# Half-by-half RMS norm with its temporaries in PSUM, a shortened final norm, an earlier spill of x, and a retimed modulation dot-product schedule

A Trainium2 kernel in raw Bass, reviewed for correctness before it was run.

## The reference

~~~python
import math
import jax, jax.numpy as jnp
from jax import lax
import numpy as np
D_MODEL = 1024
BATCH = 1
SEQ = 512
DEPTH = 2
GRID_W = 64
CTX_LEN = 256
N_HEADS = 8
QK_NOPE = 64
QK_ROPE = 32
V_HEAD = 64
Q_LORA = 384
KV_LORA = 256
W_ATTN_IN = Q_LORA + KV_LORA + QK_ROPE
ATTN_SCALE = 1.0 / math.sqrt(QK_NOPE + QK_ROPE)
Q_BLOCK = 128
ROPE_THETA = 10000.0
FOURIER_GROUPS = 6
FOURIER_GROUP_W = 64
W_FOURIER = FOURIER_GROUPS * FOURIER_GROUP_W
SSM_GROUP_W = 16
SSM_GROUPS = 24
SSM_STATE = 64
W_SSM = SSM_GROUPS * SSM_GROUP_W
W_IN = W_ATTN_IN + W_FOURIER + W_SSM
N_BRANCH = 3
D_FF = 4 * D_MODEL
EPS = 1e-6
kernel_name = "hybrid_mla_fnet_s5_prefix_block"
def rms_norm(x, g):
    xf = x.astype(jnp.float32)
    y = xf * lax.rsqrt(jnp.mean(xf * xf, axis=-1, keepdims=True) + EPS)
    return (y * g.astype(jnp.float32)).astype(x.dtype)
def axial_rope_angles(n_tokens):
    rows = n_tokens // GRID_W
    r_ix, c_ix = jnp.meshgrid(jnp.arange(rows, dtype=jnp.float32),
                              jnp.arange(GRID_W, dtype=jnp.float32), indexing="ij")
    r_ix, c_ix = r_ix.reshape(-1), c_ix.reshape(-1)
    half = QK_ROPE // 2
    inv = ROPE_THETA ** (-jnp.arange(0, half, 2, dtype=jnp.float32) / half)
    ang = jnp.concatenate([r_ix[:, None] * inv, c_ix[:, None] * inv], axis=-1)
    return jnp.cos(ang), jnp.sin(ang)
def apply_rope(x, cos, sin):
    h = QK_ROPE // 2
    x1, x2 = x[..., :h], x[..., h:]
    cos, sin = cos.astype(x.dtype), sin.astype(x.dtype)
    return jnp.concatenate([x1 * cos - x2 * sin, x2 * cos + x1 * sin], axis=-1)
def mla_q(z_a, q_norm, w_uq):
    bsz, n, _ = z_a.shape
    q = (rms_norm(z_a[..., :Q_LORA], q_norm) @ w_uq).reshape(bsz, n, N_HEADS, QK_NOPE + QK_ROPE)
    return q[..., :QK_NOPE], q[..., QK_NOPE:]
def mla_kv(z_a, kv_norm, w_ukv):
    bsz, n, _ = z_a.shape
    c_kv = rms_norm(z_a[..., Q_LORA:Q_LORA + KV_LORA], kv_norm)
    kv = (c_kv @ w_ukv).reshape(bsz, n, N_HEADS, QK_NOPE + V_HEAD)
    k_rope = z_a[..., Q_LORA + KV_LORA:]
    return kv[..., :QK_NOPE], kv[..., QK_NOPE:], k_rope
def attend(q_nope, q_rope, k_nope, k_rope, v):
    s = jnp.einsum('bqhd,bkhd->bhqk', q_nope, k_nope, preferred_element_type=jnp.float32)
    s = s + jnp.einsum('bqhr,bkr->bhqk', q_rope, k_rope, preferred_element_type=jnp.float32)
    p = jax.nn.softmax(s * ATTN_SCALE, axis=-1).astype(v.dtype)
    return jnp.einsum('bhqk,bkhd->bqhd', p, v)
def latent_attention(q_nope, q_rope, k_nope, k_rope, v):
    bsz, n, h, _ = q_nope.shape
    nb = n // Q_BLOCK
    qn = q_nope.reshape(bsz, nb, Q_BLOCK, h, QK_NOPE).transpose(1, 0, 2, 3, 4)
    qr = q_rope.reshape(bsz, nb, Q_BLOCK, h, QK_ROPE).transpose(1, 0, 2, 3, 4)
    o = lax.map(lambda a: attend(a[0], a[1], k_nope, k_rope, v), (qn, qr))
    return o.transpose(1, 0, 2, 3, 4).reshape(bsz, n, h * V_HEAD)
def fourier_mix(z):
    bsz, n, _ = z.shape
    u = z.astype(jnp.float32).reshape(bsz, n, FOURIER_GROUPS, FOURIER_GROUP_W)
    y = jnp.fft.fftn(u, axes=(1, 3), norm="ortho").real
    return y.reshape(bsz, n, W_FOURIER).astype(z.dtype)
def s5_discretize(a_re, a_im, log_step, b_re, b_im):
    a = lax.complex(a_re.astype(jnp.float32), a_im.astype(jnp.float32))
    dt = jnp.exp(log_step.astype(jnp.float32))[..., None]
    a_bar = jnp.exp(dt * a)
    b = lax.complex(b_re.astype(jnp.float32), b_im.astype(jnp.float32))
    b_bar = ((a_bar - 1.0) / a)[..., None] * b
    return a_bar, b_bar
def _ssm_combine(left, right):
    a_l, b_l = left
    a_r, b_r = right
    return a_l * a_r, a_r * b_l + b_r
def ssm_scan(a_bar, bu, init, reverse):
    if init is not None:
        idx = -1 if reverse else 0
        bu = bu.at[:, idx].add(a_bar * init)
    a = jnp.broadcast_to(a_bar, (1,) + bu.shape[1:])
    _, s = lax.associative_scan(_ssm_combine, (a, bu), reverse=reverse, axis=1)
    return s
def s5_states(z, a_bar, b_bar, init_f, init_b):
    bsz, n, _ = z.shape
    u = z.astype(jnp.float32).reshape(bsz, n, SSM_GROUPS, SSM_GROUP_W)
    s_f = ssm_scan(a_bar[0], jnp.einsum('blgp,gnp->blgn', u, b_bar[0]), init_f, reverse=False)
    s_b = ssm_scan(a_bar[1], jnp.einsum('blgp,gnp->blgn', u, b_bar[1]), init_b, reverse=True)
    return s_f, s_b
def s5_readout(z, s_f, s_b, c_re, c_im, d, w_glu, b_glu):
    bsz, n, _ = z.shape
    cmat = lax.complex(c_re.astype(jnp.float32), c_im.astype(jnp.float32))
    y = (jnp.einsum('blgn,gpn->blgp', s_f, cmat[0]) + jnp.einsum('blgn,gpn->blgp', s_b, cmat[1])).real
    y = y.reshape(bsz, n, W_SSM) + d.astype(jnp.float32) * z.astype(jnp.float32)
    y = jax.nn.gelu(y).astype(z.dtype)
    return y * jax.nn.sigmoid(y @ w_glu + b_glu)
def merge_branches(h, o_attn, o_f, o_s, lp):
    g = jax.nn.sigmoid(h @ lp["w_gate"] + lp["b_gate"])
    g_a, g_f, g_s = jnp.split(g, N_BRANCH, axis=-1)
    m = (g_a * (o_attn @ lp["w_br_attn"]) + g_f * (o_f @ lp["w_br_fourier"])
         + g_s * (o_s @ lp["w_br_ssm"]))
    return m @ lp["w_out"]
def sq_relu_mlp(h, lp):
    return jnp.square(jax.nn.relu(h @ lp["w_mlp1"])) @ lp["w_mlp2"]
def hybrid_layer(x, xc, ada_lat, ada_ctx, lp, update_ctx):
    bsz, n, _ = x.shape
    sh1, sc1, g1, sh2, sc2, g2 = jnp.split(ada_lat[:, None, :], 6, axis=-1)
    csh1, csc1, cg1, csh2, csc2, cg2 = jnp.split(ada_ctx, 6)
    h = rms_norm(x, lp["ln1"]) * (1.0 + sc1) + sh1
    hc = rms_norm(xc, lp["ln1"]) * (1.0 + csc1) + csh1
    w_in = lp["w_in"]
    f0, s0 = W_ATTN_IN, W_ATTN_IN + W_FOURIER
    z = h @ w_in
    za, zf, zs = z[..., :f0], z[..., f0:s0], z[..., s0:]
    zca = hc @ w_in[:, :f0]
    zcs = hc @ w_in[:, s0:]
    cos, sin = axial_rope_angles(n)
    qn, qr = mla_q(za, lp["q_norm"], lp["w_uq"])
    qr = apply_rope(qr, cos[:, None, :], sin[:, None, :])
    kn, v, kr = mla_kv(za, lp["kv_norm"], lp["w_ukv"])
    kr = apply_rope(kr, cos, sin)
    ckn, cv, ckr = mla_kv(zca, lp["kv_norm"], lp["w_ukv"])
    o_attn = latent_attention(qn, qr, jnp.concatenate([ckn, kn], axis=1),
                              jnp.concatenate([ckr, kr], axis=1), jnp.concatenate([cv, v], axis=1))
    o_f = fourier_mix(zf)
    a_bar, b_bar = s5_discretize(lp["ssm_a_re"], lp["ssm_a_im"], lp["ssm_log_step"],
                                 lp["ssm_b_re"], lp["ssm_b_im"])
    cs_f, cs_b = s5_states(zcs, a_bar, b_bar, None, None)
    s_f, s_b = s5_states(zs, a_bar, b_bar, cs_f[:, -1], cs_b[:, 0])
    o_s = s5_readout(zs, s_f, s_b, lp["ssm_c_re"], lp["ssm_c_im"], lp["ssm_d"], lp["w_glu"], lp["b_glu"])
    x = x + g1 * merge_branches(h, o_attn, o_f, o_s, lp)
    x = x + g2 * sq_relu_mlp(rms_norm(x, lp["ln2"]) * (1.0 + sc2) + sh2, lp)
    if update_ctx:
        lc = xc.shape[1]
        cqn, cqr = mla_q(zca, lp["q_norm"], lp["w_uq"])
        co_attn = attend(cqn, cqr, ckn, ckr, cv).reshape(bsz, lc, N_HEADS * V_HEAD)
        co_f = fourier_mix(hc @ w_in[:, f0:s0])
        co_s = s5_readout(zcs, cs_f, cs_b, lp["ssm_c_re"], lp["ssm_c_im"], lp["ssm_d"],
                          lp["w_glu"], lp["b_glu"])
        xc = xc + cg1 * merge_branches(hc, co_attn, co_f, co_s, lp)
        xc = xc + cg2 * sq_relu_mlp(rms_norm(xc, lp["ln2"]) * (1.0 + csc2) + csh2, lp)
    return x, xc
def setup_inputs(seed: int = 0) -> dict:
    key = jax.random.key(seed)
    ks = iter(jax.random.split(key, 40))
    f32 = jnp.float32
    def nrm(shape, scale):
        return jax.random.normal(next(ks), shape, f32) * scale
    def gain(shape):
        return 1.0 + 0.02 * jax.random.normal(next(ks), shape, f32)
    L = DEPTH
    n_idx = jnp.arange(SSM_STATE, dtype=f32)
    return {
        "x": nrm((BATCH, SEQ, D_MODEL), 1.0),
        "c": nrm((BATCH, D_MODEL), 1.0),
        "ctx": nrm((BATCH, CTX_LEN, D_MODEL), 1.0),
        "c_ctx": nrm((D_MODEL,), 1.0),
        "ada_w": nrm((L, D_MODEL, 6 * D_MODEL), D_MODEL ** -0.5),
        "ada_b": nrm((L, 6 * D_MODEL), 0.02),
        "ln1": gain((L, D_MODEL)),
        "ln2": gain((L, D_MODEL)),
        "w_in": nrm((L, D_MODEL, W_IN), D_MODEL ** -0.5),
        "q_norm": gain((L, Q_LORA)),
        "w_uq": nrm((L, Q_LORA, N_HEADS * (QK_NOPE + QK_ROPE)), Q_LORA ** -0.5),
        "kv_norm": gain((L, KV_LORA)),
        "w_ukv": nrm((L, KV_LORA, N_HEADS * (QK_NOPE + V_HEAD)), KV_LORA ** -0.5),
        "ssm_a_re": -0.5 + nrm((L, 2, SSM_GROUPS, SSM_STATE), 0.01),
        "ssm_a_im": jnp.pi * n_idx + nrm((L, 2, SSM_GROUPS, SSM_STATE), 0.01),
        "ssm_log_step": jax.random.uniform(next(ks), (L, 2, SSM_GROUPS), f32,
                                           minval=math.log(1e-3), maxval=math.log(1e-1)),
        "ssm_b_re": nrm((L, 2, SSM_GROUPS, SSM_STATE, SSM_GROUP_W), (2 * SSM_GROUP_W) ** -0.5),
        "ssm_b_im": nrm((L, 2, SSM_GROUPS, SSM_STATE, SSM_GROUP_W), (2 * SSM_GROUP_W) ** -0.5),
        "ssm_c_re": nrm((L, 2, SSM_GROUPS, SSM_GROUP_W, SSM_STATE), 0.5),
        "ssm_c_im": nrm((L, 2, SSM_GROUPS, SSM_GROUP_W, SSM_STATE), 0.5),
        "ssm_d": nrm((L, W_SSM), 1.0),
        "w_glu": nrm((L, W_SSM, W_SSM), W_SSM ** -0.5),
        "b_glu": nrm((L, W_SSM), 0.02),
        "w_br_attn": nrm((L, N_HEADS * V_HEAD, D_MODEL), (N_HEADS * V_HEAD) ** -0.5),
        "w_br_fourier": nrm((L, W_FOURIER, D_MODEL), W_FOURIER ** -0.5),
        "w_br_ssm": nrm((L, W_SSM, D_MODEL), W_SSM ** -0.5),
        "w_gate": nrm((L, D_MODEL, N_BRANCH * D_MODEL), D_MODEL ** -0.5),
        "b_gate": nrm((L, N_BRANCH * D_MODEL), 0.02),
        "w_out": nrm((L, D_MODEL, D_MODEL), D_MODEL ** -0.5),
        "w_mlp1": nrm((L, D_MODEL, D_FF), D_MODEL ** -0.5),
        "w_mlp2": nrm((L, D_FF, D_MODEL), D_FF ** -0.5),
        "final_norm": gain((D_MODEL,)),
    }
def reference(x, c, ctx, c_ctx, ada_w, ada_b, ln1, ln2, w_in, q_norm, w_uq, kv_norm, w_ukv,
              ssm_a_re, ssm_a_im, ssm_log_step, ssm_b_re, ssm_b_im, ssm_c_re, ssm_c_im, ssm_d,
              w_glu, b_glu, w_br_attn, w_br_fourier, w_br_ssm, w_gate, b_gate, w_out,
              w_mlp1, w_mlp2, final_norm):
    xc = ctx
    silu_c = jax.nn.silu(c)
    silu_cc = jax.nn.silu(c_ctx)
    for l in range(DEPTH):
        ada_lat = silu_c @ ada_w[l] + ada_b[l]
        ada_ctx = silu_cc @ ada_w[l] + ada_b[l]
        lp = dict(ln1=ln1[l], ln2=ln2[l], w_in=w_in[l], q_norm=q_norm[l], w_uq=w_uq[l],
                  kv_norm=kv_norm[l], w_ukv=w_ukv[l], ssm_a_re=ssm_a_re[l], ssm_a_im=ssm_a_im[l],
                  ssm_log_step=ssm_log_step[l], ssm_b_re=ssm_b_re[l], ssm_b_im=ssm_b_im[l],
                  ssm_c_re=ssm_c_re[l], ssm_c_im=ssm_c_im[l], ssm_d=ssm_d[l], w_glu=w_glu[l],
                  b_glu=b_glu[l], w_br_attn=w_br_attn[l], w_br_fourier=w_br_fourier[l],
                  w_br_ssm=w_br_ssm[l], w_gate=w_gate[l], b_gate=b_gate[l], w_out=w_out[l],
                  w_mlp1=w_mlp1[l], w_mlp2=w_mlp2[l])
        x, xc = hybrid_layer(x, xc, ada_lat, ada_ctx, lp, update_ctx=(l < DEPTH - 1))
    return rms_norm(x, final_norm)
_drawn_inputs = setup_inputs
def setup_inputs(seed=0):
    import zlib
    import numpy as np
    out = dict(_drawn_inputs(seed))
    spreads = {}
    factors = {'ln1': 6.682,
     'ln2': 2.732,
     'q_norm': 8.0,
     'kv_norm': 8.0,
     'ssm_a_re': 8.0,
     'b_glu': 8.0,
     'b_gate': 8.0,
     'final_norm': 2.888}
    for name, (base, spread) in spreads.items():
        noise = np.random.default_rng([zlib.crc32(name.encode()), seed]).standard_normal(out[name].shape)
        drawn = base * np.exp(spread * noise) if base else spread * noise
        out[name] = __import__('jax').numpy.asarray(drawn.astype(out[name].dtype))
    for name, factor in factors.items():
        out[name] = (out[name] * factor).astype(out[name].dtype)
    return out
~~~

## The kernel before

This version passed the check below.

Parts that the change does not touch are left out, as marked.

~~~python
from contextlib import ExitStack
import numpy as np
import concourse.bass as bass
from concourse import mybir
F32 = mybir.dt.float32
F32R = mybir.dt.float32r
ALU = mybir.AluOpType
ACT = mybir.ActivationFunctionType
AXX = mybir.AxisListType.X
P = 128
D = 1024
KD = D // P
LAT, CTX = 512, 256
TOK = LAT + CTX
DEPTH = 2
HEADS = 8
NOPE, ROPE, VH = 64, 32, 64
QL, KVL = 384, 256
KQ, KKV = QL // P, KVL // P
SCALE = 1.0 / float(np.sqrt(NOPE + ROPE))
GROUPS, GP, NS = 24, 16, 64
CH = 8
NC = TOK // CH
NCL, NCC = LAT // CH, CTX // CH
SCAN_LOW = ((2, 2, 2, 3, 4), (18, 18, 18, 18, 18))
SCAN_EARLY = 64
SCAN_FOLD = (25, 48)
SCAN_LATE = 56
HL, HC = LAT // 2 + 1, CTX // 2 + 1
TWINS, ALONE = 62, 4
FOLDS = 3 * (TWINS + ALONE)
FOLD_ROWS = ((0, 96), (96, FOLDS))
FOLD_TWINS = (96, 3 * TWINS - 96)
FOLD_BANK = ((3, 2), (1, 2))
LINE_BANKS = (((0, 0), (0, 512), (1, 0), (1, 512)), ((0, 0), (0, 512), (2, 512), (3, 512)))
EPS = 1e-6
N_IN, N_GATES, N_BRANCH, N_OUT, QUARTERS = 12, 24, 10, 8, 4
N_PAIRS = 4
GATES, BRANCHES = N_IN, N_IN + N_GATES + N_PAIRS
OUTS = BRANCHES + N_BRANCH
MLP = OUTS + N_OUT
N_TILES = MLP + QUARTERS * 16
ENDS = (2, 5, 9)
TURN = (0, 3, 1, 2)
VALUES_PAIR = (2, 3)
def slots(l):
    before, between = 16, 5 - (l == 0)
    gates = [("gate", k) for k in range(3 - 2 * l, N_GATES)]
    return (gates[:before - 1] + [("y", i) for i in range(3)] + gates[before - 1:before - 1 + between]
            + [("glu", o) for o in range(3)] + gates[before - 1 + between:]
            + [("key", 0), ("query", 0), ("query", 1)])
RAW_SLOTS, W_SLOTS = 2, 4
ADA_TILES = 48
ADA_BLOCKS = ADA_TILES // 8
ADA_FIRST, ADA_MIXER = 2, ADA_BLOCKS
ADA_AFTER = {3: 2, 4: 3, 5: 4}
DOT_SLOTS, DOT_AHEAD = 2, 6
VECTOR_AT = 3
def dots_of(t):
    if t <= VECTOR_AT or t == SECOND_AT or t >= 60:
        return 0
    if t % 16 < 8:
        return 0 if t in (22, 32, 38, 48) else 1
    return 2 if t in (13, 14, 15, 56, 57, 58, 59) or 16 <= t < 48 and t % 2 and t != 45 else 1
SECOND_AT = 46
DOT_AT = tuple(t for t in range(64) for _ in range(dots_of(t)))[:64]
assert DOT_AT[ADA_TILES - 1] < SECOND_AT < DOT_AT[ADA_TILES]
DOTS = len(DOT_AT)
assert DOTS == 64
DOT_ITEMS = ("vector",) + tuple(range(ADA_TILES)) + ("second",) + tuple(range(ADA_TILES, DOTS))
S5_PARTS = 6
SG = GROUPS // S5_PARTS
MLP_IN, MLP_OUT = 24, 40
FIRST_STORES = {15: (("out", 0), ("out", 1)), 16: (("out", 2), ("kernel", 0), ("kernel", 1)),
                17: (("out", 3), ("out", 4), ("kernel", 2), ("kernel", 3)),
                18: (("out", 5), ("kernel", 4), ("kernel", 5))}
IN_PAIRS = ((0, 1, 2, 3, 1, 2, 0, 1, 2, 0, 1, 0), (0, 1, 2, 3, 1, 2, 0, 1, 0, 2, 3, 1))
FIRST_GATE = (1, 3)
KEY_SUMS = (3, 0)
# ... lines 80 to 85 left out
FULL = 4
SUMS_AT, SPREAD_AT = 2, 4
END_BANKS = ((((2, 0), (2, 1), (1, 0), (1, 1)), ((0, 0), (0, 1), (2, 0), (2, 1))),
             (((0, 1), (1, 1), (2, 1), (0, 0)), ((1, 0), (2, 0), (0, 1), (1, 1))))
EARLY = tuple(np.cumsum([0, 2 * KD, 4 * GROUPS, DEPTH * ADA_TILES, DEPTH * 2 * KD, P]).tolist())
# ... lines 91 to 110 left out
def build(nc, A, out, book):
    ctx = ExitStack()
    with ctx:
        BASE = 1152
        EXTRA, CONST = BASE, BASE + 15744
        RING = CONST + 8640
        HREG = RING + (RAW_SLOTS + 2 * W_SLOTS) * KD * P * 4
        REST = HREG + 2 * KD * TOK * 4
# ... lines 119 to 244 left out
        W = 86016
# ... lines 246 to 266 left out
        ps = ctx.enter_context(nc.psum_tensor("ps", [P, 4, 1024], F32))
        def dram(name, shape):
            return nc.dram_tensor(name, shape, F32, kind="Internal").ap()
# ... lines 270 to 277 left out
        def signal(name):
            signals.append(Signal(ctx.enter_context(nc.semaphore(name)), book.setdefault(name, {})))
# ... lines 280 to 421 left out
        def low_step(pe, p, w, k, n):
            for h, a, b in halves_of(n):
                ins = pe.matmul(bank(p, h, a, b), whi[:, w % W_SLOTS, k * P:(k + 1) * P], hl[:, k, a:b],
                                start=False, stop=(k == KD - 1))
            return ins
        def product_step(pe, p, w, k, xh, xl, n):
# ... lines 428 to 438 left out
        def wait_w(pe, t):
            pe.wait_ge(w_split.sem, 2 * (t + 1))
        def half_spans(n):
            m = n // 2
            return ((0, 0, m, 0),), (((1, m, LAT, 0), (1, LAT, n, 1)) if n > LAT else ((1, m, n, 0),))
        def added(key, k, h=None):
            l, w = key
            what = (l, k) if w == 2 else (l - 1, "mlp", QUARTERS - 1, k)
            return what if h is None else (*what, h)
        def end_bank(key, n, k, h):
            l, w = key
            p, b = END_BANKS[l if w == 2 else l - 1][h][k - FULL]
            return ps[:, p, 512 * b:512 * b + n // 2]
        def half_bank_of(p, n, h):
            return ps[:, p, 512 * h:512 * h + n // 2] if n > LAT else ps[:, p, h * (n // 2):(h + 1) * (n // 2)]
        def norm_bank(n, h):
            return ps[:, 3, 512 * h:512 * h + n // 2]
        def pe_sums(pe, key, n, h):
            pe.wait_ge(sq_used.sem, sq_used.at((key, KD - 1, h)))
            for b in range(n // (2 * P)):
                c = h * (n // 2) + b * P
                ins = pe.matmul(norm_bank(n, h)[:, 2 * b:2 * b + 2], sqa[:, c:c + P], ones[:, 0:2],
                                start=True, stop=True, skip_group_check=True)
            ins.then_inc(sq_summed.sem, sq_summed.mark((key, h)))
        def pe_spread(pe, key, n, h):
            pe.wait_ge(diag_ready.sem, diag_ready.at((key, h)))
            c = h * (n // 2)
            pe.matmul(norm_bank(n, h), ones[:, :], diag_h[:, c:c + n // 2], start=True, stop=True).then_inc(
                rstd_spread.sem, rstd_spread.mark((key, h)))
        def pe_end(pe, key, n, w, xh, xl):
            for h in range(2):
                a, b = h * (n // 2), (h + 1) * (n // 2)
                for k in range(FULL, KD):
                    t = w + k - FULL
                    if h == 0:
                        wait_w(pe, t)
                    if (h, k) == (0, FULL):
                        pe.wait_ge(x_add.sem, x_add.at(added(key, FULL - 2)))
                    elif (h, k) == (0, KD - 1) or (h, k) == (1, FULL):
                        pe.wait_ge(x_add.sem, x_add.at(added(key, FULL - 1)))
                    elif h and k >= FULL + 2:
# ... lines 480 to 514 left out
        def pe_first_sums(pe):
            key = (0, 1)
            pe.wait_ge(sq_used.sem, sq_used.at((key, KD - 1)))
            for b in range(TOK // P):
                ins = pe.matmul(ps[:, 3, 2 * b:2 * b + 2], sqa[:, b * P:b * P + P], ones[:, 0:2],
                                start=True, stop=True, skip_group_check=True)
            ins.then_inc(sq_summed.sem, sq_summed.mark(key))
        def pe_first_spread(pe):
# ... lines 523 to 526 left out
            pe_ada(pe, 7)
            pe.matmul(ps[:, 3, 512:TOK], ones[:, :], diag[:, 512:TOK], start=True, stop=True).then_inc(
                rstd_spread.sem, rstd_spread.mark(key))
            pe_turn(pe, 0)
# ... lines 531 to 563 left out
        def dve_ada(dve, i):
# ... lines 565 to 567 left out
            dve.tensor_tensor(ada[:, l, 8 * b:8 * b + 8, :].rearrange("p (j q) c -> p q j c", q=2), o,
                              ada_b[:, l, 8 * b:8 * b + 8].rearrange("p (j q) -> p q j", q=2).unsqueeze(3).to_broadcast(
                                  [P, 2, 4, 2]), ALU.add).then_inc(ada_ready.sem, ada_ready.mark(i))
            dve.wait_ge(ada_ready.sem, ada_ready.at(i))
        def act_vector(act, c):
            i = DOT_ITEMS.index(("vector", "second")[c])
            act.wait_ge(dot_full[i % DOT_SLOTS].sem, dot_full[i % DOT_SLOTS].at(i))
            if c:
                act.wait_ge(dot_used.sem, dot_used.at(ADA_TILES - 1))
            else:
                act.wait_ge(relu_ready.sem, relu_ready.at((0, 0, 2)))
            act.activation(ps[:, 2, :], dot_w[i % DOT_SLOTS][:, :], ACT.Silu).then_inc(vec_ready.sem, vec_ready.mark(c))
        def dve_dot(dve, j):
# ... lines 581 to 585 left out
            dve.scalar_tensor_tensor(w[:, :], w[:, :], 1.0, ps[:, 2, :], ALU.mult, ALU.mult,
                                     accum_out=ada[:, 1, at_, c:c + 1]).then_inc(dot_used.sem, dot_used.mark(j))
        def dve_dots_done(dve):
            dve.wait_ge(dot_used.sem, dot_used.at(DOTS - 1))
            two = DOTS - ADA_TILES
            dve.tensor_tensor(ada[:, 1, 0:two, :], ada[:, 1, 0:two, :],
                              ada_b[:, 1, 0:two].unsqueeze(2).to_broadcast([P, two, 2]), ALU.add)
            dve.tensor_tensor(ada[:, 1, two:, 0], ada[:, 1, two:, 0], ada_b[:, 1, two:], ALU.add).then_inc(
                ada_ready.sem, ada_ready.mark("dots"))
            dve.wait_ge(ada_ready.sem, ada_ready.at("dots"))
            for k in (0, KD // 2):
                dve_gain(dve, 1, 0, k, k + KD // 2, 2)
                dve_gain(dve, 1, 1, k, k + KD // 2, 1)
        def dve_gain(dve, l, w, k0, k1, n):
            r0 = ada_tile((1, 4)[w], k0)
            dve.scalar_tensor_tensor(gain[:, l, w, k0:k1, 0:n], ada[:, l, r0:r0 + k1 - k0, 0:n], 1.0,
                                     ln[:, l, w, k0:k1].unsqueeze(2).to_broadcast([P, k1 - k0, n]),
                                     ALU.add, ALU.mult).then_inc(ada_ready.sem, ada_ready.mark(("gain", l, w, k0)))
            dve.wait_ge(ada_ready.sem, ada_ready.at(("gain", l, w, k0)))
        def first_gain_constant(dve, i):
            k0 = 4 * i
            dve.scalar_tensor_tensor(gain[:, 0, 0, k0:k0 + 4], ada_b[:, 0, 8 * i + 4:8 * i + 8].unsqueeze(2).to_broadcast([P, 4, 2]),
                                     1.0, ln[:, 0, 0, k0:k0 + 4].unsqueeze(2).to_broadcast([P, 4, 2]),
                                     ALU.add, ALU.mult).then_inc(ada_ready.sem, ada_ready.mark(("constant", i)))
        def first_gain(dve, i):
            k0 = 4 * i
            o = ada_home(i)[2].rearrange("p (q j c) -> p q j c", q=2, c=2)[:, :, 2:4]
            g = gain[:, 0, 0, k0:k0 + 4, :].rearrange("p (j q) c -> p q j c", q=2)
            dve.tensor_tensor(o, o, ln[:, 0, 0, k0:k0 + 4].rearrange("p (j q) -> p q j", q=2).unsqueeze(3).to_broadcast(
                [P, 2, 2, 2]), ALU.mult).then_inc(ada_ready.sem, ada_ready.mark(("scaled", i)))
            dve.wait_ge(ada_ready.sem, ada_ready.at(("scaled", i)))
            dve.tensor_tensor(g, o, g, ALU.add).then_inc(ada_ready.sem, ada_ready.mark(("gain", 0, 0, k0)))
            dve.wait_ge(ada_ready.sem, ada_ready.at(("gain", 0, 0, k0)))
        def half_bank(l, h):
            return ps[:, 3, 512:1024] if l else ps[:, 3, 512 * (h % 2):512 * (h % 2) + 512]
# ... lines 621 to 703 left out
        def pe_layer(pe, l):
# ... lines 705 to 707 left out
            def tile(i, p):
                wait_w(pe, t0 + i)
                product(pe, p, t0 + i, full, hh, hl, TOK if i < 6 else n, True, True).then_inc(
                    w_used.sem, w_used.mark(t0 + i))
            def first_tiles(tiles, k):
# ... lines 713 to 745 left out
            if l == 0:
# ... lines 747 to 767 left out
                wait_w(pe, 2)
                pe.wait_ge(ada_ready.sem, ada_ready.at(("gain", 0, 0, 4)))
                for k in range(4):
                    first_tiles((2,), k)
# ... lines 772 to 1077 left out
            pe.wait_ge(x_add.sem, x_add.at((l, 0)))
            product(pe, 0, w + 3, full, mh, ml, n, True, True).then_inc(w_used.sem, w_used.mark(w + 3))
            pe_end(pe, (l, 2), n, w + FULL, mh, ml)
            base = t0 + MLP
            pe_start(pe, (l, 2), n, base)
            for t in range(3, QUARTERS * 16 - 4):
# ... lines 1084 to 1093 left out
                if m < KD:
                    product(pe, p, base + t, full, hh, hl, n, True, True).then_inc(
                        w_used.sem, w_used.mark(base + t))
                elif m == KD:
                    for k in range(KD):
                        pe.wait_ge(midl_ready.sem, midl_ready.at((l, q, k)))
                        ins = product_step(pe, p, base + t, k, midh, midl, n)
                    ins.then_inc(w_used.sem, w_used.mark(base + t))
                elif m > KD:
                    product(pe, p, base + t, full, midh, midl, n, True, True).then_inc(
                        w_used.sem, w_used.mark(base + t))
                if l == 0:
                    if MLP_IN <= t < MLP_IN + 2 * S5_PARTS:
                        pe_half(pe, 1, t - MLP_IN)
                    if t == MLP_OUT:
                        pe.wait_ge(prep_act.sem, prep_act.at((1, "bin", 2 * S5_PARTS - 1)))
                    if MLP_OUT <= t < MLP_OUT + 2 * S5_PARTS and (t - MLP_OUT) % 2 == 0:
                        pe_kernels(pe, 1, (t - MLP_OUT) // 2)
            if l == 0:
                pe.wait_ge(ada_ready.sem, ada_ready.at("dots"))
                pe.wait_ge(prep_act.sem, prep_act.at((1, "v", S5_PARTS - 1)))
            pe_end(pe, (l + 1, 1), n, base + QUARTERS * 16 - 4, midh, midl)
        block = ctx.enter_context(nc.Block())
        @block.tensor
        def _(pe):
            pe.wait_ge(ones_ready.sem, ones_ready.at(1))
            pe.wait_ge(silu_ready.sem, silu_ready.at(0))
            for s in range(2):
                pe_ada(pe, s)
            pe_first_sums(pe)
            for s in range(2, 6):
                pe_ada(pe, s)
            pe_first_spread(pe)
            for l in range(DEPTH):
                pe_layer(pe, l)
            pe_sums(pe, (DEPTH, 1), LAT, 1)
            pe_spread(pe, (DEPTH, 1), LAT, 1)
        w_main = A["w_main"]
        n_all = DEPTH * N_TILES
        @block.sync
        def _(sp):
# ... lines 1135 to 1163 left out
            for t in range(3, n_all):
# ... lines 1165 to 1191 left out
                if 0 <= tile < QUARTERS * 16:
                    for j in range(DOTS):
                        i = DOT_ITEMS.index(j) + DOT_SLOTS
                        if DOT_AT[j] == tile and i < len(DOT_ITEMS):
                            sp.wait_ge(dot_used.sem, dot_used.at(j))
                            load_dot(i)
            for h in range(2):
# ... lines 1199 to 1204 left out
        def _(pool):
            def split(t0, u, i):
# ... lines 1207 to 1209 left out
                if not t0 and u == 0:
                    pool.wait_ge(sq_used.sem, sq_used.at(((0, 1), KD - 1)))
                if not t0 and u == 2:
                    pool.wait_ge(prep_dve.sem, prep_dve.at((0, "power", 2)))
# ... lines 1214 to 1219 left out
            for u in range(W_SLOTS):
                split(False, u, 0)
            with pool.Fori(1, n_all // W_SLOTS) as i:
                for u in range(W_SLOTS):
                    split(True, u, i)
        def act_square(act, key, n, k, h=None):
            a, b = (0, n) if h is None else (h * (n // 2), (h + 1) * (n // 2))
# ... lines 1227 to 1229 left out
                act.wait_ge(x_part[k // 2].sem, x_part[k // 2].at(0))
            if k >= 2:
                act.wait_ge(sq_used.sem, sq_used.at((key, max(k - 2, 1)) if h is None or k < FULL + 2 else (key, k - 2, h)))
            act.activation(sqt[:, k % 2, a:b], x[:, k, a:b], ACT.Square).then_inc(
                sq_ready.sem, sq_ready.mark((key, k) if h is None else (key, k, h)))
        def act_first_root(act):
            act.wait_ge(sq_summed.sem, sq_summed.at((0, 1)))
            act.activation(root[:, :], ps[:, 3, 0:TOK // 64], ACT.Sqrt, bias=eps_col[:, 0:1],
                           scale=1.0 / D).then_inc(rms_ready.sem, rms_ready.mark((0, 1)))
        def act_root(act, key, n, h):
            act.wait_ge(sq_summed.sem, sq_summed.at((key, h)))
            act.activation(root_h[:, h, 0:n // 128], norm_bank(n, h)[:, 0:n // 128], ACT.Sqrt, bias=eps_col[:, 0:1],
                           scale=1.0 / D).then_inc(rms_ready.sem, rms_ready.mark((key, h)))
        def act_norm(act, key, n):
            last = key == (DEPTH, 1)
            for k in range(FULL):
                act_square(act, key, n, k)
            for k in range(FULL, KD):
                act_square(act, key, n, k, 0)
            act_square(act, key, n, FULL, 1)
            act_root(act, key, n, 0)
            act_square(act, key, n, FULL + 1, 1)
            for k in range(KD):
                if k == 4:
                    act_square(act, key, n, KD - 2, 1)
                if k == 7:
                    act_square(act, key, n, KD - 1, 1)
                if not last:
                    act_hi_half(act, key, n, k, 0)
            act_root(act, key, n, 1)
            if not last:
                for k in range(KD):
                    act_hi_half(act, key, n, k, 1)
        def act_hi_half(act, key, n, k, h):
            l, w = key
            at_ = ada_tile(0 if w == 1 else 3, k)
            act.wait_ge(nt_ready.sem, nt_ready.at((*key, k, h)))
            for _, a, b, s in half_spans(n)[h]:
                ins = act.activation(hh[:, k, a:b], nt_h[:, k % 2, a:b], ACT.Identity, bias=ada[:, l, at_, s:s + 1])
            ins.then_inc(hi_ready.sem, hi_ready.mark((*key, k, h)))
        def act_hi(act, l, w, n, k):
            at_ = ada_tile(0 if w == 1 else 3, k)
            pieces = (l, w, k) == (0, 1, 0)
            act.wait_ge(nt_ready.sem, nt_ready.at("piece" if pieces else (l, w, k)))
            for s, (a, b) in enumerate(spans(n)):
                if pieces and s:
                    act.wait_ge(nt_ready.sem, nt_ready.at((l, w, k)))
                ins = act.activation(hh[:, k, a:b], nt[:, k % 2, a:b], ACT.Identity, bias=ada[:, l, at_, s:s + 1])
                if pieces and s == 0:
                    ins.then_inc(hi_ready.sem, hi_ready.mark("piece"))
            ins.then_inc(hi_ready.sem, hi_ready.mark((l, w, k)))
        def act_layer(act, l):
            n, ncl = (TOK, NC) if l == 0 else (LAT, NCL)
            if l == 0:
                for k in range(KD // 2):
                    act_hi(act, 0, 1, TOK, k)
                act.dma_start(s5[0].b_in[:], A["ssm_b"][0]).then_inc(prep_loaded.sem, prep_loaded.mark(0, 16))
                act_rows(act, 1)
                for k in range(KD // 2, KD):
                    act_hi(act, 0, 1, TOK, k)
                for dst, name in ((b_gate, "b_gate"), (qkn, "qkn"), (b_glu, "b_glu"), (ssm_d, "ssm_d"),
                                  (fnorm, "fnorm"), (rope, "rope")):
                    act.dma_start(dst[:], A[name]).then_inc(consts_in.sem, consts_in.mark(0, 16))
                load_c(act, 0)
            else:
                act_norm(act, (1, 1), TOK)
            if l == 0:
                act.wait_ge(lo_ready.sem, lo_ready.at((0, 1, KD - 1)))
            else:
                act.wait_ge(lo_ready.sem, lo_ready.at((1, 1, KD - 1, 1)))
                act.wait_ge(bin_stored.sem, bin_stored.at(S5_PARTS - 1))
                act.dma_start(x_d, x[:, :, :]).then_inc(x_spilled.sem, x_spilled.mark(l, 16))
                act.wait_ge(x_spilled.sem, x_spilled.at(l))
                for j in range(2):
                    act.wait_ge(c_stored[j].sem, c_stored[j].at((1, S5_PARTS - 2 + j)))
                    act.wait_ge(v_stored[j].sem, v_stored[j].at((1, S5_PARTS - 2 + j)))
                act.dma_start(bint[:].rearrange("p g r s -> p (g r s)"), bin_d).then_inc(
                    bint_in.sem, bint_in.mark(l, 16))
            def evacuate(i, dst, p):
                act.wait_ge(w_used.sem, w_used.at(l * N_TILES + i))
                m = TOK if i < 6 else n
                act.copy(halved(dst[:, 0:m], m), pair(p, m)).then_inc(in_act.sem, in_act.mark((l, i)))
            def square(j):
                src, m = (zkv[:, j], TOK) if j < KKV else (zq[:, j - KKV], n)
                act.activation(sq_s[:, j, 0:m], src[:, 0:m], ACT.Square).then_inc(sn_sq.sem, sn_sq.mark((l, j)))
            def square_high(j):
                src, m = (zkv[:, j], TOK) if j < KKV else (zq[:, j - KKV], n)
# ... lines 1317 to 1433 left out
            act.wait_ge(sn_used.sem, sn_used.at((l, 0)))
            act.activation(rs_q[:, 0:n], ps[:, 2, 0:n], ACT.Sqrt, bias=eps_col[:, 0:1], scale=1.0 / (KQ * P)).then_inc(
                sn_root.sem, sn_root.mark((l, 0)))
            if l:
# ... lines 1438 to 1497 left out
            for s, (what, k) in enumerate(order):
# ... lines 1499 to 1520 left out
                elif what == "glu":
                    act.wait_ge(glu_done.sem, glu_done.at((l, k)))
                    if k == 0:
                        act.wait_ge(gelu.sem, gelu.at((l, 2)))
                    act.activation(yp[:, k, 0:n], ps[:, p, 0:n], ACT.Sigmoid, bias=b_glu[:, l, k:k + 1]).then_inc(
                        glu_sig.sem, glu_sig.mark((l, k)))
                    if k == 2:
# ... lines 1528 to 1545 left out
            for h2 in range(4):
# ... lines 1547 to 1551 left out
                def exponent(u):
# ... lines 1553 to 1556 left out
                    act.activation(pr[:, u % 3, a:TOK], ps[:, u % 2, a:TOK], ACT.Exp,
                                                      bias=nmx[:, u % 4:u % 4 + 1], scale=1.0,
                                                      accum_out=sm[:, u % 4:u % 4 + 1]).then_inc(
                                                          exp_ready.sem, exp_ready.mark((l, h2, u)))
                exponent(0)
# ... lines 1562 to 1599 left out
            act.wait_ge(oh_ready.sem, oh_ready.at((l, 3)))
            act.dma_start(x[:, :, :], A["x_t"] if l == 0 else x_d).then_inc(x_in.sem, x_in.mark(("out", l), 16))
            for m in range(KD):
                act.wait_ge(m_ready.sem, m_ready.at((l, m)))
# ... lines 1604 to 1643 left out
        def _(act):
            act.dma_start(early[:], A["early"]).then_inc(early_in.sem, early_in.mark(0, 16))
            act.wait_ge(ones_ready.sem, ones_ready.at(1))
            act.activation(sm[:, 0:1], eps_col[:, 0:1], ACT.Silu).then_inc(silu_ready.sem, silu_ready.mark("table"))
            act.wait_ge(early_in.sem, early_in.at(0))
            act.activation(svec[:, :, 0:2], cvec, ACT.Silu).then_inc(silu_ready.sem, silu_ready.mark(0))
# ... lines 1650 to 1658 left out
            act_norm(act, (DEPTH, 1), LAT)
        def add_squares(dve, key, k, n, h=None):
            a, b = (0, n) if h is None else (h * (n // 2), (h + 1) * (n // 2))
            dve.wait_ge(sq_ready.sem, sq_ready.at((key, k) if h is None else (key, k, h)))
            if k > 1:
                dve.wait_ge(sq_used.sem, sq_used.at((key, k - 1) if h is None or k == FULL else (key, k - 1, h)))
            if k:
                dve.tensor_tensor(sqa[:, a:b], sqt[:, 0, a:b] if k == 1 else sqa[:, a:b], sqt[:, k % 2, a:b],
                                  ALU.add).then_inc(sq_used.sem, sq_used.mark((key, k) if h is None else (key, k, h)))
        def first_invert(dve):
            key = (0, 1)
# ... lines 1670 to 1685 left out
                              root_h[:, h, 0:n // 128:2].unsqueeze(2).to_broadcast(shape), ALU.mult).then_inc(
                                  diag_ready.sem, diag_ready.mark((key, h)))
        def normalised(dve, key, n, k, h):
            l, w = key
            if k == 0:
                dve.wait_ge(rstd_spread.sem, rstd_spread.at((key, h)))
            if key == (DEPTH, 1):
                a = h * (n // 2)
                dve.scalar_tensor_tensor(xo[:, k, a:a + n // 2], x[:, k, a:a + n // 2], fnorm[:, k:k + 1], norm_bank(n, h),
                                         ALU.mult, ALU.mult).then_inc(fin_ready.sem, fin_ready.mark((k, h)))
                return
            if k >= 2:
                dve.wait_ge(lo_ready.sem, lo_ready.at((*key, k - 2, h)))
            for _, a, b, s in half_spans(n)[h]:
                c = a - h * (n // 2)
                ins = dve.scalar_tensor_tensor(nt_h[:, k % 2, a:b], x[:, k, a:b], gain[:, l, w - 1, k, s:s + 1],
                                               norm_bank(n, h)[:, c:c + b - a], ALU.mult, ALU.mult)
            ins.then_inc(nt_ready.sem, nt_ready.mark((*key, k, h)))
            if k:
                low_half(dve, key, n, k - 1, h)
        def low_half(dve, key, n, k, h):
            l, w = key
            if key == (DEPTH, 1):
                return
            dve.wait_ge(hi_ready.sem, hi_ready.at((*key, k, h)))
            at_ = ada_tile(0 if w == 1 else 3, k)
            for _, a, b, s in half_spans(n)[h]:
                ins = dve.scalar_tensor_tensor(hl[:, k, a:b], nt_h[:, k % 2, a:b], ada[:, l, at_, s:s + 1],
                                               hh[:, k, a:b].bitcast(F32), ALU.add, ALU.subtract)
            ins.then_inc(lo_ready.sem, lo_ready.mark((*key, k, h)))
        def residual_half(dve, key, n, k, h, w):
            if h:
                dve.wait_ge(w_used.sem, w_used.at(w + k - FULL))
            else:
                dve.wait_ge(half_done.sem, half_done.at((key, k)))
            l, row = (key[0], 2) if key[1] == 2 else (key[0] - 1, 5)
            for _, a, b, s in half_spans(n)[h]:
                c = a - h * (n // 2)
                ins = dve.scalar_tensor_tensor(x[:, k, a:b], end_bank(key, n, k, h)[:, c:c + b - a],
                                               ada[:, l, ada_tile(row, k), s:s + 1], x[:, k, a:b], ALU.mult, ALU.add)
            ins.then_inc(x_add.sem, x_add.mark(added(key, k, h)))
        def dve_end(dve, key, n, w):
            for k in range(FULL, KD):
                residual_half(dve, key, n, k, 0, w)
                add_squares(dve, key, k - 1, n, None if k == FULL else 0)
            add_squares(dve, key, KD - 1, n, 0)
            residual_half(dve, key, n, FULL, 1, w)
            invert(dve, key, n, 0)
            add_squares(dve, key, FULL, n, 1)
            residual_half(dve, key, n, FULL + 1, 1, w)
            for k in range(KD):
                if k == 2:
                    add_squares(dve, key, FULL + 1, n, 1)
                if k == 4:
                    residual_half(dve, key, n, KD - 2, 1, w)
                if k == 7:
                    residual_half(dve, key, n, KD - 1, 1, w)
                normalised(dve, key, n, k, 0)
            add_squares(dve, key, KD - 2, n, 1)
            low_half(dve, key, n, KD - 1, 0)
            add_squares(dve, key, KD - 1, n, 1)
            invert(dve, key, n, 1)
            for k in range(KD):
                normalised(dve, key, n, k, 1)
            low_half(dve, key, n, KD - 1, 1)
        def dve_norm(dve, l, w, n, first=0, last=KD):
            def lo(k):
                dve.wait_ge(hi_ready.sem, hi_ready.at((l, w, k)))
                at_ = ada_tile(0 if w == 1 else 3, k)
                for s, (a, b) in enumerate(spans(n)):
                    ins = dve.scalar_tensor_tensor(hl[:, k, a:b], nt[:, k % 2, a:b], ada[:, l, at_, s:s + 1],
                                                   hh[:, k, a:b].bitcast(F32), ALU.add, ALU.subtract)
                ins.then_inc(lo_ready.sem, lo_ready.mark((l, w, k)))
            dve.wait_ge(rstd_spread.sem, rstd_spread.at((l, w)))
            for k in range(first, last):
                if k >= 2:
                    dve.wait_ge(lo_ready.sem, lo_ready.at((l, w, k - 2)))
                for s, (a, b) in enumerate(spans(n)):
                    ins = dve.scalar_tensor_tensor(nt[:, k % 2, a:b], x[:, k, a:b], gain[:, l, w - 1, k, s:s + 1],
                                                   ps[:, 3, a:b], ALU.mult, ALU.mult)
                    if (l, w, k, s) == (0, 1, 0, 0):
# ... lines 1767 to 1779 left out
        def dve_layer(dve, l):
# ... lines 1781 to 1787 left out
            if l == 0:
# ... lines 1789 to 1806 left out
                for c in range(S5_PARTS):
                    output_tables(dve, 0, c)
                dve.tensor_copy(ones_r[:], ones[:]).then_inc(ones_ready.sem, ones_ready.mark(("rounded", 0)))
                dve.wait_ge(c_stored[0].sem, c_stored[0].at((0, 3)))
            else:
                for i in range(3):
                    inputs(i)
                dve.tensor_copy(ones_r[:], ones[:]).then_inc(ones_ready.sem, ones_ready.mark(("rounded", 1)))
            def square_low(j):
                m = TOK if j < KKV else n
# ... lines 1817 to 1819 left out
            def scale(q, src, rs, kts, m):
                if q == 0:
                    dve.tensor_scalar(qkn[:, l, 0:KQ], qkn[:, l, 0:KQ], SCALE, None, ALU.mult).then_inc(
                        rstd_ready.sem, rstd_ready.mark((l, "gain")))
                    dve.wait_ge(rstd_ready.sem, rstd_ready.at((l, "gain")))
                dve.wait_ge(sn_root.sem, sn_root.at((l, q)))
                dve.reciprocal(rs[:, 0:m], rs[:, 0:m]).then_inc(rstd_ready.sem, rstd_ready.mark((l, "s", q)))
# ... lines 1827 to 1978 left out
            for h2 in range(4):
                units = [(j, b) for b in range(nq) for j in range(2)]
                def maximum(u):
# ... lines 1982 to 1984 left out
                    dve.tensor_reduce(nmx[:, c:c + 1], ps[:, u % 2, (0 if b < 4 else 512):TOK], AXX, ALU.max,
                                      negate=True).then_inc(nmax_ready.sem, nmax_ready.mark((l, h2, u)))
                maximum(0)
                if h2 == 0:
                    low_query(0, 1, pairs[1])
                maximum(1)
                for u, (j, b) in enumerate(units):
                    dve.wait_ge(exp_ready.sem, exp_ready.at((l, h2, u)))
                    c = u % 4
                    dve.reciprocal(rsm[:, c:c + 1], sm[:, c:c + 1]).then_inc(
                        rsum_ready.sem, rsum_ready.mark((l, h2, u)))
                    dve.wait_ge(rsum_ready.sem, rsum_ready.at((l, h2, u)))
# ... lines 1997 to 2072 left out
            for t in range(QUARTERS * 16 - 4):
# ... lines 2074 to 2084 left out
                else:
# ... lines 2086 to 2088 left out
                    if q == QUARTERS - 1 and m:
                        add_squares(dve, (l + 1, 1), m - 1, n)
                if l == 0:
                    if KD <= t < KD + 5:
                        (coefficients, powers, inverses, input_weights, table_rows)[t - KD](dve, 1)
                    for c in range(S5_PARTS):
                        if t == MLP_IN - 2 + 2 * c:
                            input_tables(dve, 1, c)
                        if t == MLP_OUT - 2 + 2 * c:
                            if c == 0:
                                spread_inputs(dve, 1)
                            output_tables(dve, 1, c)
                    for j in range(DOTS):
                        if DOT_AT[j] == t:
                            dve_dot(dve, j)
                    if t == DOT_AT[-1]:
                        dve_dots_done(dve)
            dve_end(dve, (l + 1, 1), n, base + QUARTERS * 16 - 4)
        def do(dve, ins, key):
            ins.then_inc(prep_dve.sem, prep_dve.mark(key))
            dve.wait_ge(prep_dve.sem, prep_dve.at(key))
        steps_done = [0]
        def tt(dve, o, a, b, op, key=None):
            steps_done[0] += 1
            do(dve, dve.tensor_tensor(o, a, b, op), key or ("step", steps_done[0]))
        def ts(dve, o, a, c1, c2, op1, op2=None):
            steps_done[0] += 1
            do(dve, dve.tensor_scalar(o, a, c1, c2, op1, op2) if op2 else dve.tensor_scalar(o, a, c1, c2, op1),
               ("step", steps_done[0]))
        def stt(dve, o, a, c, b, op1, op2, key=None):
            steps_done[0] += 1
            do(dve, dve.scalar_tensor_tensor(o, a, c, b, op1, op2), key or ("step", steps_done[0]))
        def cmul(dve, o_re, o_im, xr, xi, yr, yi, ta, tb, negate=False, key=None):
            tt(dve, ta, xr, yr, ALU.mult)
            tt(dve, tb, xi, yi, ALU.mult)
# ... lines 2124 to 2234 left out
        def _(dve):
            dve.memset(svec[:], 0.0).then_inc(ones_ready.sem, ones_ready.mark("svec"))
            dve.memset(ones[:], 1.0).then_inc(ones_ready.sem, ones_ready.mark(0))
            dve.memset(eps_col[:], EPS).then_inc(ones_ready.sem, ones_ready.mark(1))
            dve.wait_ge(ones_ready.sem, ones_ready.at(1))
            dve.wait_ge(early_in.sem, early_in.at(0))
# ... lines 2241 to 2253 left out
def lay_out(inp):
    f = np.ascontiguousarray
    a = {k: np.asarray(v) for k, v in inp.items()}
    L = DEPTH
# ... lines 2258 to 2347 left out
def kernel(**inputs):
# ... lines 2349 to 2352 left out
    for _ in range(2):
        nc = bacc.Bacc("TRN2", target_bir_lowering=False, num_devices=1, dynamic_dma_scratch_size=1024)
        aps = {k: nc.dram_tensor(f"in_{k}", v.shape, F32, kind="ExternalInput").ap() for k, v in arrays.items()}
        out = nc.dram_tensor("out_t", (P, KD, LAT), F32, kind="ExternalOutput").ap()
# ... lines 2357 to 2361 left out
~~~

## The change

The change shortens the serial stretch at each norm. The first token half's scaled activations go into two idle PSUM banks instead of SBUF, and the last tile's squares in the final norm are summed by the tensor engine straight from the square buffer. The square-root table is fetched ahead of need, and layer 1's spill of x starts as soon as the last residual is in. The modulation dot products finish by tile 57, so the tensor engine waits only for the last dot and no longer for the bias work behind it.

~~~diff
--- before.py
+++ after.py
@@ -56,12 +56,12 @@
 ADA_AFTER = {3: 2, 4: 3, 5: 4}
 DOT_SLOTS, DOT_AHEAD = 2, 6
 VECTOR_AT = 3
 def dots_of(t):
-    if t <= VECTOR_AT or t == SECOND_AT or t >= 60:
+    if t <= VECTOR_AT or t == SECOND_AT:
         return 0
     if t % 16 < 8:
-        return 0 if t in (22, 32, 38, 48) else 1
+        return 0 if t in (22, 32, 38, 48) else 2 if t in (50, 52, 54) else 1
     return 2 if t in (13, 14, 15, 56, 57, 58, 59) or 16 <= t < 48 and t % 2 and t != 45 else 1
 SECOND_AT = 46
 DOT_AT = tuple(t for t in range(64) for _ in range(dots_of(t)))[:64]
 assert DOT_AT[ADA_TILES - 1] < SECOND_AT < DOT_AT[ADA_TILES]
@@ -450,16 +450,29 @@
             p, b = END_BANKS[l if w == 2 else l - 1][h][k - FULL]
             return ps[:, p, 512 * b:512 * b + n // 2]
         def half_bank_of(p, n, h):
             return ps[:, p, 512 * h:512 * h + n // 2] if n > LAT else ps[:, p, h * (n // 2):(h + 1) * (n // 2)]
+        def nt_home(key, n, k, h):
+            if h:
+                return nt_h[:, k % 2, n // 2:n]
+            if k % 2 == 0:
+                return norm_bank(n, 1)
+            return ps[:, 2 if key == (1, 2) else 1, 512:512 + n // 2]
         def norm_bank(n, h):
             return ps[:, 3, 512 * h:512 * h + n // 2]
         def pe_sums(pe, key, n, h):
-            pe.wait_ge(sq_used.sem, sq_used.at((key, KD - 1, h)))
+            apart = key == (DEPTH, 1) and h == 1
+            pe.wait_ge(sq_used.sem, sq_used.at((key, KD - 1 - apart, h)))
             for b in range(n // (2 * P)):
                 c = h * (n // 2) + b * P
                 ins = pe.matmul(norm_bank(n, h)[:, 2 * b:2 * b + 2], sqa[:, c:c + P], ones[:, 0:2],
-                                start=True, stop=True, skip_group_check=True)
+                                start=(b == 0 or not apart), stop=not apart, skip_group_check=True)
+            if apart:
+                pe.wait_ge(sq_ready.sem, sq_ready.at((key, KD - 1, h)))
+                for b in range(n // (2 * P)):
+                    c = h * (n // 2) + b * P
+                    ins = pe.matmul(norm_bank(n, h)[:, 2 * b:2 * b + 2], sqt[:, (KD - 1) % 2, c:c + P], ones[:, 0:2],
+                                    start=False, stop=True, skip_group_check=True)
             ins.then_inc(sq_summed.sem, sq_summed.mark((key, h)))
         def pe_spread(pe, key, n, h):
             pe.wait_ge(diag_ready.sem, diag_ready.at((key, h)))
             c = h * (n // 2)
@@ -1109,9 +1122,9 @@
                         pe.wait_ge(prep_act.sem, prep_act.at((1, "bin", 2 * S5_PARTS - 1)))
                     if MLP_OUT <= t < MLP_OUT + 2 * S5_PARTS and (t - MLP_OUT) % 2 == 0:
                         pe_kernels(pe, 1, (t - MLP_OUT) // 2)
             if l == 0:
-                pe.wait_ge(ada_ready.sem, ada_ready.at("dots"))
+                pe.wait_ge(dot_used.sem, dot_used.at(DOTS - 1))
                 pe.wait_ge(prep_act.sem, prep_act.at((1, "v", S5_PARTS - 1)))
             pe_end(pe, (l + 1, 1), n, base + QUARTERS * 16 - 4, midh, midl)
         block = ctx.enter_context(nc.Block())
         @block.tensor
@@ -1241,8 +1254,9 @@
             act.activation(root_h[:, h, 0:n // 128], norm_bank(n, h)[:, 0:n // 128], ACT.Sqrt, bias=eps_col[:, 0:1],
                            scale=1.0 / D).then_inc(rms_ready.sem, rms_ready.mark((key, h)))
         def act_norm(act, key, n):
             last = key == (DEPTH, 1)
+            act.activation(sm[:, 0:1], eps_col[:, 0:1], ACT.Sqrt)
             for k in range(FULL):
                 act_square(act, key, n, k)
             for k in range(FULL, KD):
                 act_square(act, key, n, k, 0)
@@ -1253,8 +1267,10 @@
                 if k == 4:
                     act_square(act, key, n, KD - 2, 1)
                 if k == 7:
                     act_square(act, key, n, KD - 1, 1)
+                    if key == (1, 1):
+                        act.dma_start(x_d, x[:, :, :]).then_inc(x_spilled.sem, x_spilled.mark(1, 16))
                 if not last:
                     act_hi_half(act, key, n, k, 0)
             act_root(act, key, n, 1)
             if not last:
@@ -1264,9 +1280,11 @@
             l, w = key
             at_ = ada_tile(0 if w == 1 else 3, k)
             act.wait_ge(nt_ready.sem, nt_ready.at((*key, k, h)))
             for _, a, b, s in half_spans(n)[h]:
-                ins = act.activation(hh[:, k, a:b], nt_h[:, k % 2, a:b], ACT.Identity, bias=ada[:, l, at_, s:s + 1])
+                c = a - h * (n // 2)
+                ins = act.activation(hh[:, k, a:b], nt_home(key, n, k, h)[:, c:c + b - a], ACT.Identity,
+                                     bias=ada[:, l, at_, s:s + 1])
             ins.then_inc(hi_ready.sem, hi_ready.mark((*key, k, h)))
         def act_hi(act, l, w, n, k):
             at_ = ada_tile(0 if w == 1 else 3, k)
             pieces = (l, w, k) == (0, 1, 0)
@@ -1297,9 +1315,8 @@
                 act.wait_ge(lo_ready.sem, lo_ready.at((0, 1, KD - 1)))
             else:
                 act.wait_ge(lo_ready.sem, lo_ready.at((1, 1, KD - 1, 1)))
                 act.wait_ge(bin_stored.sem, bin_stored.at(S5_PARTS - 1))
-                act.dma_start(x_d, x[:, :, :]).then_inc(x_spilled.sem, x_spilled.mark(l, 16))
                 act.wait_ge(x_spilled.sem, x_spilled.at(l))
                 for j in range(2):
                     act.wait_ge(c_stored[j].sem, c_stored[j].at((1, S5_PARTS - 2 + j)))
                     act.wait_ge(v_stored[j].sem, v_stored[j].at((1, S5_PARTS - 2 + j)))
@@ -1697,10 +1714,11 @@
             if k >= 2:
                 dve.wait_ge(lo_ready.sem, lo_ready.at((*key, k - 2, h)))
             for _, a, b, s in half_spans(n)[h]:
                 c = a - h * (n // 2)
-                ins = dve.scalar_tensor_tensor(nt_h[:, k % 2, a:b], x[:, k, a:b], gain[:, l, w - 1, k, s:s + 1],
-                                               norm_bank(n, h)[:, c:c + b - a], ALU.mult, ALU.mult)
+                ins = dve.scalar_tensor_tensor(nt_home(key, n, k, h)[:, c:c + b - a], x[:, k, a:b],
+                                               gain[:, l, w - 1, k, s:s + 1], norm_bank(n, h)[:, c:c + b - a],
+                                               ALU.mult, ALU.mult)
             ins.then_inc(nt_ready.sem, nt_ready.mark((*key, k, h)))
             if k:
                 low_half(dve, key, n, k - 1, h)
         def low_half(dve, key, n, k, h):
@@ -1709,9 +1727,10 @@
                 return
             dve.wait_ge(hi_ready.sem, hi_ready.at((*key, k, h)))
             at_ = ada_tile(0 if w == 1 else 3, k)
             for _, a, b, s in half_spans(n)[h]:
-                ins = dve.scalar_tensor_tensor(hl[:, k, a:b], nt_h[:, k % 2, a:b], ada[:, l, at_, s:s + 1],
+                c = a - h * (n // 2)
+                ins = dve.scalar_tensor_tensor(hl[:, k, a:b], nt_home(key, n, k, h)[:, c:c + b - a], ada[:, l, at_, s:s + 1],
                                                hh[:, k, a:b].bitcast(F32), ALU.add, ALU.subtract)
             ins.then_inc(lo_ready.sem, lo_ready.mark((*key, k, h)))
         def residual_half(dve, key, n, k, h, w):
             if h:
@@ -1737,14 +1756,16 @@
                 if k == 2:
                     add_squares(dve, key, FULL + 1, n, 1)
                 if k == 4:
                     residual_half(dve, key, n, KD - 2, 1, w)
+                if k == 6:
+                    add_squares(dve, key, KD - 2, n, 1)
                 if k == 7:
                     residual_half(dve, key, n, KD - 1, 1, w)
                 normalised(dve, key, n, k, 0)
-            add_squares(dve, key, KD - 2, n, 1)
+            if key != (DEPTH, 1):
+                add_squares(dve, key, KD - 1, n, 1)
             low_half(dve, key, n, KD - 1, 0)
-            add_squares(dve, key, KD - 1, n, 1)
             invert(dve, key, n, 1)
             for k in range(KD):
                 normalised(dve, key, n, k, 1)
             low_half(dve, key, n, KD - 1, 1)
@@ -2100,9 +2121,9 @@
                             output_tables(dve, 1, c)
                     for j in range(DOTS):
                         if DOT_AT[j] == t:
                             dve_dot(dve, j)
-                    if t == DOT_AT[-1]:
+                    if t == DOT_AT[-1] + 1:
                         dve_dots_done(dve)
             dve_end(dve, (l + 1, 1), n, base + QUARTERS * 16 - 4)
         def do(dve, ins, key):
             ins.then_inc(prep_dve.sem, prep_dve.mark(key))
~~~

## The check

The check is the build for the chip, then a run in the instruction-level simulator with its race detector on. The run must end, and the outputs must be finite and agree with the reference within bounds. The ways it can end:

A. it passes
B. a data race: two accesses to the same memory (SBUF, PSUM or DRAM) that nothing orders, a PSUM bank conflict among them
C. a semaphore race: a wait that different increments can meet, or an increment or clear that is not ordered with a wait and can change what the wait sees
D. deadlock or hang: instructions wait on each other for ever, whether the build finds the cycle, the simulator stops, or the run times out
E. NaN or inf turns up in an output or on the way
F. wrong values: finite, but they differ from the reference by more than the check allows
G. a read of memory that was never written or still holds another tile's data, or an access out of bounds
H. the build refuses the kernel: no space, an operand or instruction that the hardware rules do not allow, or a check of the builder such as low-precision accumulation
I. the chip stops the program with an error

## The review, before the run

**Dot schedule.** Counting `dots_of`: 15 dots through t=15, 34 through 31, 40 through 39, 48 through 45, and 50 through 47. Tiles 48 to 55 now give 10, and tiles 56 and 57 give 2 each, which makes 64. `DOT_AT[47]` = 45 < 46 < `DOT_AT[48]` = 47, so the assert holds. `dve_dots_done` runs at t=58, inside the 60-trip loop. No tile has more than two dots, so two slots suffice and sync's `dot_used` waits stay behind reachable work.

**PE wait on `dot_used`.** PSUM pair 2 holds the vector that the dots read. The last dot's increment covers all earlier dots, so `pe_end` may write (2,0) and (2,1). ACT reads `ada[:, 1]` only after `nt_ready`, which DVE raises after `dve_dots_done` and its waits.

The old wait fired at t=59, after that tile's residual, so it also ordered that PSUM read. Now the `x_add` waits in `pe_end` do this: FULL-1 at (0,7) and (1,4); FULL-2 at (0,4) covers only the residual of the tile before. Bank (1,0) is written at (0,6). This is safe if tile 59 sits in pair 0, as `product(pe, 0, w + 3, ...)` does in the out stage that shares `END_BANKS[0]`. The MLP pair rule is among the lines left out. This place deserves the least trust.

**Even temporary, bank (3,1).** DVE writes it after `rstd_spread` of half 0, which follows PE's `prep_act` wait and all earlier evacuations. ACT reads after `nt_ready`. `low_half` reads after `hi_ready`, and the next write waits `lo_ready` of k-2. PE's half-1 sums write this bank after `sq_used` (7,1). That add is issued after `normalised(7)`, which contains `low_half(6)`, the last reader. The code already lets a later increment on one engine cover earlier instructions, as in the two-span loops.

**Odd temporary.** For keys (0,2) and (1,1) it is bank (1,1). `END_BANKS[0]` uses that bank only for half 0, k=7, whose residual is read before the loop and ordered through ACT's square. For (1,2) it is (2,1), used only by half 0, k=6. In each case the half-1 end banks avoid the odd temporary's bank. Half-0 start tiles go to (p,0). Half-1 start tiles reach (1,1) only behind `hi_ready` of half 1, which follows `low_half(7,0)`.

**PSUM rules.** Each DVE instruction has one PSUM input, the output is fp32, and the spread bank (3,0) differs from both homes. 384 or 256 columns fit a bank.

**Final sums.** With `apart`, b=0 starts and clears the written bits of the whole bank. b=1 without start therefore overwrites, and the second pass accumulates. The Trainium skill's PSUM page describes this zero region. `sq_used` (6,1) exists, no shown wait asks for the skipped (7,1), and PE waits `sq_ready` for `sqt` slot 1. DVE's later read of x[:, 7] is ordered through squares, sums, root and `invert`.

**Square order.** `add_squares(6,1)` at k=6 needs ACT's square issued at k=4, which needs the residual DVE issued at k=4. The square for k=7 needs `sq_used` (5,1), raised at k=2. There is no cycle.

**Spill of x.** The DMA follows the square of (7,1), which depends on the last residual. Later accesses to x are reads until ACT's unchanged `x_spilled` and `lo_ready` waits. There is still one mark, key 1, of 16.

**Table preload.** The write to `sm[:, 0:1]` has no increment. Attention's readers finish before `oh_ready`, which ACT has waited for, and later exponent writes come after many cross-engine waits. It is safe if `sm` shares no bytes with other live data; its use at kernel start suggests that.

**Half 1.** `nt_home` returns the same `nt_h` bytes as before.

Chances: A 79%, B 10%, C 1%, D 3%, E 1%, F 3%, G 1%, H 2%, I 0%.

Forecast: A

## The result

The version passed the check. It also gave the right result on a Trainium2 chip.

## Which parts matter

Each of these was run through the same check:

- the change without its part at lines 457 to 461 (from `pe.wait_ge(sq_used.sem, sq_used.at((key, KD - 1, h)))`) of the kernel before: failed with a data race ("RaceCondition: Single-core race (core 0) / READ(sqa_127) without proper synchronization with prior op WRITE(sqa_127) which is DVE instruction #1996, but this READ is only synchronized with DVE instructions through #1991. / Prior Instruction I-19667 : DVE TensorTensor wait:S[sq_used]>=48 out=[dt.float32@sqa_127_set+256:[[768, 128], [1, 256]]] in=[dt.float32@sqa_127_set+256:[[768, 128], [1, 256]], dt.float32@sqt_126_set+1024:[[1536, 128], [1, 256]]] op=AluOpType.add  update:S[sq_used]++1")
- the change without its part at lines 1113 to 1257 (from `pe.wait_ge(ada_ready.sem, ada_ready.at("dots"))`) of the kernel before: deadlocked ("DeadlockException: Deadlock detected! / simulate(): machine quiescent with 17 timeline(s) still parked — deadlock: /   core 0 I-13325: parked on SemWait { wait: SyncWait { sync_type: semaphore, id: 108, ant_name: Some("w_split"), wait_mode: sem_ge_imm, wait_value: Some(268), wait_reg: None }, receive_overhead_ns: 0 }")
- the change without its part at lines 1268 to 1301 (from `ins = act.activation(hh[:, k, a:b], nt_h[:, k % 2, a:b], ACT.Identity,`) of the kernel before: read memory that it had not written, or went out of bounds ("RuntimeError: Attempt to read data for sbuf tensor nt_h_130 (id: 87) accessed memory that's potentially conflicting with /   - oal_114 (line 120, ")

## Why

**Final norm sums.** In `pe_sums`, `apart` lowers the wait to `sq_used.at((key, KD - 1 - apart, h))`, the tile-6 add. `dve_end` skips the tile-7 add for that key, and PE takes those squares from `sqt` slot 1 after `sq_ready`.

The run without the `pe_sums` part raced on `sqa`. The named add writes `sqa` from column 256 and reads `sqt` at 1024 = 768 + 256, so it is an odd tile's half 1 with n = 512. It waits for 48. Seven marks for the first norm, 11 for each of the next three, then 3 + 4 + 1 make 48, which is (4, 1) of the final norm. The add is therefore tile 5, half 1. The calls behind the first norm's seven and behind the norms (0, 2) and (1, 2) are left out. DVE no longer marks the key the old wait names. How `at` answers for an unmarked key is left out.

The flags must match too. With n = 512, b is 0 and 1. Only b = 0 starts, so b = 1 overwrites behind cleared bits and the second pass adds. A start on b = 1 would clear b = 0's bits, and the second pass would then replace that sum with a finite wrong one (not run).

**The moved temporaries.** `normalised`, `act_hi_half` and `low_half` must all use `nt_home`. The run that kept ACT's old read of `nt_h` failed because those bytes potentially conflict with `oal_114`. That run also kept the old spill beside the new one, but the error named is the read.

Even tiles use bank (3,1), which PE's half-1 sums write later. `add_squares(dve, key, KD - 1, n, 1)` stands after the loop, so its mark follows `low_half` of tile 6, the last reader. Moving that add ahead of `normalised(dve, key, n, 7, 0)` would leave no shown wait that orders the read against PE (not run). Rewrites of a home are held by `lo_ready` of k - 2.

**The spill of x.** The new `dma_start` follows ACT's square of (7, 1), and the wait on `x_spilled` stays in `act_layer`. The second run dropped the new DMA while the old one stayed deleted, so no shown line raised `x_spilled`.

In code order, ACT's `x_spilled` wait comes after its norm and before its evacuations of layer 1. The one parked wait printed, `w_split` at 268, has the value that `wait_w` forms for t = 133, though the message does not say which engine waits. Tile 133 is layer 1's input tile 11, since N_TILES is 122. The lines that raise `w_split` are left out. The missing increment is the likely root, but the chain from it to that wait runs through lines left out. That part also holds PE's new wait and the `Sqrt` preload, so the run tests neither alone.

**The dot schedule.** The 64 dots end at tile 57, and `dve_dots_done` runs at `DOT_AT[-1] + 1` = 58, inside `range(QUARTERS * 16 - 4)`. Had the last dot stayed at 59, the +1 would have pointed to a trip that never comes, and layer 1's gains would have stayed unbuilt (not run). PE's wait on the last `dot_used` covers pair 2, which the dots read.

**Not settled.** The pass shows that tile 59's PSUM read and the unsignalled write to `sm[:, 0:1]` raised no race. The rule that gives tile 59 its PSUM pair, and `sm`'s placement, are left out. No run isolates the dot timing, the odd tiles' banks or the reordered adds.

## On a chip

One chip run gave the right result, so no wrong value appeared there; one run does not cover every interleaving. The Trainium skill's PSUM page says that two engines in one bank and quadrant at once raise an error and spoil reads, so the moved temporaries rely on the semaphore order in the code. No timing is shown, so the gain from the preload and the earlier spill is open.

## The review in hindsight

The forecast was right. A careful step was the one on bank (3,1), which no run isolates: the review found PE's half-1 sums as the next writer, `low_half(6)` as the last reader, and the add after the loop as the order between them. It also matched the skipped add with the lowered wait: "no shown wait asks for the skipped (7,1)". The run that kept the old wait raced at just that pairing.

The review called the spill "still one mark, key 1, of 16", which is the count that the deadlocked run lost.

Two places were left conditional: tile 59's PSUM read once PE's wait moved earlier, and the bytes of `sm`. Both depend on lines left out, and the review said what each needed. The pass closes them for this kernel without showing the lines.

For half 0 the review traced the new homes and, since the writer and both readers moved, had no need to ask what a stale read of `nt_h` would meet. The run shows `oal_114` in potential conflict there, so the simulator refused ACT's reader when it was left on the old home.

## What to carry to other kernels

When a buffer gets a new home, list its writer and every reader and move them together; here one reader left behind hit bytes in conflict with another tensor. When an increment is dropped, find every wait that names it: the run that kept the old wait raced. When a DMA is moved, check that exactly one issue still feeds the wait. When a sum in PSUM is split over several matmuls, check that no start falls in the same bank and 32-partition quadrants while a sum there is still open, since the Trainium skill's PSUM page says that a start clears the written bits of the whole bank in the quadrants the matmul writes.
